# Rescheduling around the two dense projections: transposes of the mixed rows spread over more steps, first two steps of each block interleaved, xT and weight prefetch moved, final norm summed in halves

A Trainium2 kernel in raw Bass, reviewed for correctness before it was run.

## The reference

~~~python
import jax, jax.numpy as jnp
from jax import lax
import numpy as np
D_MODEL = 1024
BATCH = 1
SEQ = 512
DEPTH = 1
D_MIX = D_MODEL
RET_HEADS = 4
RET_WIDTH = D_MIX // 2
RET_HEAD_DIM = RET_WIDTH // RET_HEADS
RET_CHUNK = 128
ROPE_BASE = 10000.0
SGU_GROUPS = 4
SGU_WIDTH = D_MIX - RET_WIDTH
SGU_GROUP_DIM = SGU_WIDTH // SGU_GROUPS
SGU_CHUNK = 128
IN_COLS = 4 * RET_WIDTH + 2 * SGU_WIDTH
N_EXPERT_GROUPS = 4
EXPERTS_PER_GROUP = 8
TOP_K = 2
EXPERT_FF = D_MODEL // 4
ROUTER_BIAS_SCALE = 0.01
EPS = 1e-6
kernel_name = 'hybrid_retention_sgu_hmoe_block'
def rmsnorm(x, gain):
    x32 = x.astype(jnp.float32)
    y = x32 * lax.rsqrt(jnp.mean(x32 * x32, axis=-1, keepdims=True) + EPS)
    return (y * gain.astype(jnp.float32)).astype(x.dtype)
def rotary(x, positions):
    d = x.shape[-1]
    half = d // 2
    inv_freq = ROPE_BASE ** (-jnp.arange(half, dtype=jnp.float32) * 2.0 / d)
    ang = positions.astype(jnp.float32)[:, :, None, None] * inv_freq
    cos, sin = jnp.cos(ang), jnp.sin(ang)
    x32 = x.astype(jnp.float32)
    x1, x2 = x32[..., :half], x32[..., half:]
    return jnp.concatenate([x1 * cos - x2 * sin, x1 * sin + x2 * cos], axis=-1)
def retention(q, k, v, gate, positions, gn_gain):
    out_dtype = gate.dtype
    B, S, _ = q.shape
    H, dh, C = RET_HEADS, RET_HEAD_DIM, RET_CHUNK
    N = S // C
    q = rotary(q.reshape(B, S, H, dh), positions)
    k = rotary(k.reshape(B, S, H, dh), positions) * (dh ** -0.5)
    v = v.reshape(B, S, H, dh).astype(jnp.float32)
    log_gamma = jnp.log(1.0 - 2.0 ** (-5.0 - jnp.arange(H, dtype=jnp.float32)))
    idx = jnp.arange(C, dtype=jnp.float32)
    diff = idx[:, None] - idx[None, :]
    decay_intra = jnp.where(diff >= 0.0,
                            jnp.exp(log_gamma[:, None, None] * jnp.maximum(diff, 0.0)), 0.0)
    qc = q.reshape(B, N, C, H, dh)
    kc = k.reshape(B, N, C, H, dh)
    vc = v.reshape(B, N, C, H, dh)
    scores = jnp.einsum('bnihd,bnjhd->bnhij', qc, kc) * decay_intra
    intra = jnp.einsum('bnhij,bnjhe->bnihe', scores, vc)
    k_decay = jnp.exp(log_gamma[:, None] * (C - 1.0 - idx))
    kv = jnp.einsum('bnjhd,hj,bnjhe->nbhde', kc, k_decay, vc)
    chunk_decay = jnp.exp(log_gamma * C)[None, :, None, None]
    def step(state, kv_n):
        return state * chunk_decay + kv_n, state
    _, state_prev = lax.scan(step, jnp.zeros((B, H, dh, dh), jnp.float32), kv)
    q_decay = jnp.exp(log_gamma[:, None] * (idx + 1.0))
    cross = jnp.einsum('bnihd,nbhde,hi->bnihe', qc, state_prev, q_decay)
    o = (intra + cross).reshape(B, S, H, dh)
    mu = jnp.mean(o, axis=-1, keepdims=True)
    var = jnp.mean(jnp.square(o - mu), axis=-1, keepdims=True)
    o = ((o - mu) * lax.rsqrt(var + EPS)).reshape(B, S, RET_WIDTH) * gn_gain.astype(jnp.float32)
    return (jax.nn.silu(gate.astype(jnp.float32)) * o).astype(out_dtype)
def spatial_gating(u, v, w_s, b_s, norm_gain):
    B, S, _ = u.shape
    G, dg, C = SGU_GROUPS, SGU_GROUP_DIM, SGU_CHUNK
    N = S // C
    v32 = v.astype(jnp.float32).reshape(B, N, C, G, dg)
    v32 = v32 * lax.rsqrt(jnp.mean(v32 * v32, axis=-1, keepdims=True) + EPS)
    v32 = v32 * norm_gain.astype(jnp.float32).reshape(G, dg)
    causal = jnp.tril(jnp.ones((C, C), jnp.float32))
    w = w_s.astype(jnp.float32) * causal
    s = jnp.einsum('gij,bnjgc->bnigc', w, v32) + b_s.astype(jnp.float32).T[None, None, :, :, None]
    out = u.astype(jnp.float32).reshape(B, N, C, G, dg) * s
    return out.reshape(B, S, SGU_WIDTH).astype(u.dtype)
def hierarchical_moe(h, w_rg, b_rg, w_re, b_re, w_gate_up, w_up, w_down):
    B, S, D = h.shape
    T = B * S
    G, E = N_EXPERT_GROUPS, EXPERTS_PER_GROUP
    t = h.reshape(T, D)
    t32 = t.astype(jnp.float32)
    group_logits = t32 @ w_rg.astype(jnp.float32) + b_rg.astype(jnp.float32)
    group_prob = jax.nn.softmax(group_logits, axis=-1)
    gsel = jax.nn.one_hot(jnp.argmax(group_logits, axis=-1), G, dtype=jnp.float32)
    gweight = jnp.sum(group_prob * gsel, axis=-1)
    exp_logits = jnp.einsum('td,gde->tge', t32, w_re.astype(jnp.float32)) + b_re.astype(jnp.float32)
    sel_logits = jnp.sum(exp_logits * gsel[:, :, None], axis=1)
    top_v, top_i = lax.top_k(sel_logits, TOP_K)
    top_w = jax.nn.softmax(top_v, axis=-1)
    ew = jnp.sum(jax.nn.one_hot(top_i, E, dtype=jnp.float32) * top_w[..., None], axis=1)
    gates = (gweight[:, None] * gsel)[:, :, None] * ew[:, None, :]
    y = jnp.zeros((T, D), jnp.float32)
    for g in range(G):
        a = jnp.einsum('td,edf->tef', t, w_gate_up[g])
        b = jnp.einsum('td,edf->tef', t, w_up[g])
        act = jax.nn.silu(a) * b * gates[:, g, :, None].astype(a.dtype)
        y = y + jnp.einsum('tef,efd->td', act, w_down[g]).astype(jnp.float32)
    return y.reshape(B, S, D).astype(h.dtype)
def setup_inputs(seed: int = 0) -> dict:
    key = jax.random.key(seed)
    ks = jax.random.split(key, 17)
    G, E, F = N_EXPERT_GROUPS, EXPERTS_PER_GROUP, EXPERT_FF
    nrm = jax.random.normal
    return {
        'x': nrm(ks[0], (BATCH, SEQ, D_MODEL), jnp.float32),
        'positions': jnp.broadcast_to(jnp.arange(SEQ, dtype=jnp.int32), (BATCH, SEQ)),
        'norm_mix_gain': 1.0 + 0.02 * nrm(ks[1], (DEPTH, D_MODEL), jnp.float32),
        'w_in': nrm(ks[2], (DEPTH, D_MODEL, IN_COLS), jnp.float32) * D_MODEL ** -0.5,
        'ret_gn_gain': 1.0 + 0.02 * nrm(ks[3], (DEPTH, RET_WIDTH), jnp.float32),
        'sgu_norm_gain': 1.0 + 0.02 * nrm(ks[4], (DEPTH, SGU_WIDTH), jnp.float32),
        'sgu_w': nrm(ks[5], (DEPTH, SGU_GROUPS, SGU_CHUNK, SGU_CHUNK), jnp.float32) * SGU_CHUNK ** -0.5,
        'sgu_b': 1.0 + 0.1 * nrm(ks[6], (DEPTH, SGU_GROUPS, SGU_CHUNK), jnp.float32),
        'w_out': nrm(ks[7], (DEPTH, D_MIX, D_MODEL), jnp.float32) * D_MIX ** -0.5,
        'norm_ffn_gain': 1.0 + 0.02 * nrm(ks[8], (DEPTH, D_MODEL), jnp.float32),
        'w_router_group': nrm(ks[9], (DEPTH, D_MODEL, G), jnp.float32) * D_MODEL ** -0.5,
        'b_router_group': ROUTER_BIAS_SCALE * nrm(ks[10], (DEPTH, G), jnp.float32),
        'w_router_expert': nrm(ks[11], (DEPTH, G, D_MODEL, E), jnp.float32) * D_MODEL ** -0.5,
        'b_router_expert': ROUTER_BIAS_SCALE * nrm(ks[12], (DEPTH, G, E), jnp.float32),
        'w_expert_gate_up': nrm(ks[13], (DEPTH, G, E, D_MODEL, F), jnp.float32) * D_MODEL ** -0.5,
        'w_expert_up': nrm(ks[14], (DEPTH, G, E, D_MODEL, F), jnp.float32) * D_MODEL ** -0.5,
        'w_expert_down': nrm(ks[15], (DEPTH, G, E, F, D_MODEL), jnp.float32) * F ** -0.5,
        'final_norm_gain': 1.0 + 0.02 * nrm(ks[16], (D_MODEL,), jnp.float32),
    }
def reference(x, positions, norm_mix_gain, w_in, ret_gn_gain, sgu_norm_gain, sgu_w, sgu_b, w_out,
              norm_ffn_gain, w_router_group, b_router_group, w_router_expert, b_router_expert,
              w_expert_gate_up, w_expert_up, w_expert_down, final_norm_gain):
    R, U = RET_WIDTH, SGU_WIDTH
    splits = [R, 2 * R, 3 * R, 4 * R, 4 * R + U]
    for l in range(DEPTH):
        h = rmsnorm(x, norm_mix_gain[l])
        proj = h @ w_in[l]
        q, k, v, gate, u, vs = jnp.split(proj, splits, axis=-1)
        ret = retention(q, k, v, gate, positions, ret_gn_gain[l])
        sgu = spatial_gating(jax.nn.gelu(u, approximate=False), jax.nn.gelu(vs, approximate=False),
                             sgu_w[l], sgu_b[l], sgu_norm_gain[l])
        x = x + jnp.concatenate([ret, sgu], axis=-1) @ w_out[l]
        x = x + hierarchical_moe(rmsnorm(x, norm_ffn_gain[l]), w_router_group[l], b_router_group[l],
                                 w_router_expert[l], b_router_expert[l], w_expert_gate_up[l],
                                 w_expert_up[l], w_expert_down[l])
    return rmsnorm(x, final_norm_gain)
_drawn_inputs = setup_inputs
def setup_inputs(seed=0):
    import zlib
    import numpy as np
    out = dict(_drawn_inputs(seed))
    spreads = {}
    factors = {'ret_gn_gain': 8.933,
     'sgu_norm_gain': 11.403,
     'b_router_group': 11.735,
     'b_router_expert': 18.801,
     'final_norm_gain': 8.176,
     'norm_ffn_gain': 2.748}
    for name, (base, spread) in spreads.items():
        noise = np.random.default_rng([zlib.crc32(name.encode()), seed]).standard_normal(out[name].shape)
        drawn = base * np.exp(spread * noise) if base else spread * noise
        out[name] = __import__('jax').numpy.asarray(drawn.astype(out[name].dtype))
    for name, factor in factors.items():
        out[name] = (out[name] * factor).astype(out[name].dtype)
    return out
~~~

## The kernel before

This version passed the check below.

Parts that the change does not touch are left out, as marked.

~~~python
from contextlib import ExitStack
import numpy as np
import concourse.bass as bass
from concourse import mybir
P = 128
F32 = mybir.dt.float32
F32R = mybir.dt.float32r
F16 = mybir.dt.float16
I32 = mybir.dt.int32
U32 = mybir.dt.uint32
ALU = mybir.AluOpType
ACT = mybir.ActivationFunctionType
AX = mybir.AxisListType.X
D = 1024
S = 512
NT = S // P
ND = D // P
H = 4
DH = 128
HALF = DH // 2
R = H * DH
NB_IN = 6
NB = NB_IN + 2
G = 4
EPG = 8
NE = G * EPG
FF = 256
NF = FF // P
TOPK = 2
WIN = 64
RANKS = S
NWIN = RANKS // WIN
UNUSED = 2048
NPAIR = NE // 2
GATE_STEP = 2.0 ** 11
SUMS = 2 * NT
BY_POOL = 1
EARLY_SUMS = 6
EPS = 1e-6
ROPE_BASE = 10000.0
NEG = -3.0e38
MAGIC = 1.5 * 2.0 ** 23
PI_BELOW = 3.1415925
TWO_PI = (6.28125, 4059 * 2.0 ** -21, 2 * np.pi - 6.28125 - 4059 * 2.0 ** -21)
RAW = 4
RING = 6
GP = RING // 2
NGROUP = NPAIR // GP
LAST = NPAIR - GP * (NGROUP - 1)
SMALL = 16 * 14
BLOCK_COL = [1, 0, 2, 5, 4, 3]
KB, QB, VB, VSB, UB, GB = range(6)
STEPS = [(b, k) for b in range(NB_IN) for k in range(ND)] + \
        [(NB_IN + c, k) for c in range(2) for k in (4, 5, 6, 7, 0, 1, 2, 3)]
NSTEP = len(STEPS)
C_ID, C_CAUSAL = 0, 128
C_QD, C_KD, C_CD, C_FREQ, C_I32, C_EPS = 256, 260, 264, 268, 332, 364
C_N = 368
H_BEFORE, H_ONES, H_PLACE, H_BASE, H_TOKEN, H_NUMBER = 0, 128, 256, 384, 416, 420
H_N = H_NUMBER + S
# ... lines 61 to 80 left out
class Banks:
# ... lines 82 to 93 left out
    def wait_free(self, eng, item):
        i, before = self.turn(item)
        if before:
            eng.wait_ge(self.read[i], before)
    def wait_full(self, eng, item):
        i, before = self.turn(item)
        eng.wait_ge(self.full[i], before + 1)
    def wait_read(self, eng, item):
        i, before = self.turn(item)
        eng.wait_ge(self.read[i], before + 1)
class Chain:
    def __init__(self, eng, sem):
# ... lines 106 to 111 left out
INPUTS = ["x", "positions", "norm_mix_gain", "w_in", "ret_gn_gain", "sgu_norm_gain", "sgu_w", "sgu_b",
# ... lines 113 to 116 left out
def build(nc, A, out):
    ctx = ExitStack()
    with ctx:
# ... lines 120 to 128 left out
        def psum(name):
            return ctx.enter_context(nc.psum_tensor("ps_" + name, [P, 512], F32))
        def sem(name):
            return ctx.enter_context(nc.semaphore(name))
        KiB = 1024
        const = sb("const", [P, C_N])
        consth = sb("consth", [P, H_N], F16)
        gmix = sb("gmix", [P, ND])
        gffn = sb("gffn", [P, ND])
        gffn_s = sb("gffn_s", [P, ND])
        bsgu = sb("bsgu", [P, G])
        brt = sb("brt", [P, NE + G])
        wrt = sb("wrt", [P, ND, NE + G])
        pos_i = sb("pos_i", [P, NT], I32)
        pos_f = sb("pos_f", [P, NT])
        stat = sb("stat", [P, 3 * 3, NT])
        half_ss = sb("half_ss", [P, 3, NT])
        gnstat = sb("gnstat", [P, NT, H, 6])
        gnaggr = sb("gnaggr", [P, NT, H, 2])
        gnrs = sb("gnrs", [P, 2, NT, H])
        vss = sb("vss", [P, 3, NT, G])
        actT = sb("actT", [P, NF, P])
        silu_g = sb("silu_g", [P, FF])
        acts = sb("acts", [P, FF])
        crowded = sb("crowded", [P, 1], I32)
        most = sb("most", [P, 1])
        gsub = sb("gsub", [P, NT, G])
        esub = sb("esub", [P, NT])
        e2 = sb("e2", [P, NT])
# ... lines 158 to 177 left out
        values = sb("values", [P, TOPK, NT, 4], F16)
        rest = sb("rest", [P, TOPK, NT])
        scaled = sb("scaled", [P, 2, TOPK, NT])
        row_of = sb("row_of", [P, GP, 1], I32)
        summed = sb("summed", [P, GP, 4])
        token_of = sb("token_of", [P, 1])
        gate_rest = sb("gate_rest", [P, 1])
        gate_of = sb("gate_of", [P, 1])
        used = sb("used", [P, NT, TOPK])
        spread_to = place("spread_to", [P, S], F32R, at["next"])
        at["next"] += 2 * KiB
        root_loaded = sb("root_loaded", [P, 1])
        x = sb("x", [P, NT, D])
        arena = at["next"]
        w_raw = place("w_raw", [P, RAW, R], F32, arena)
        w_hi = place("w_hi", [P, RAW, R], F32R, arena + 8 * KiB)
        w_lo = place("w_lo", [P, RAW, R], F32R, arena + 16 * KiB)
        xs = [place(f"xs{i}", [P, D], F32, arena + at_kib * KiB) for i, at_kib in enumerate((0, 20, 16))]
        hx = place("hx", [P, NT, D], F32, arena + 4 * KiB)
        xsT = place("xsT", [P, ND, P], F32, arena + 4 * KiB)
        y_hi = place("y_hi", [P, D], F32R, arena + 8 * KiB)
        y_lo = place("y_lo", [P, D], F32R, arena + 12 * KiB)
        at["next"] = arena + 24 * KiB
        ring = at["next"]
        slot_size = 24 * KiB
        wgu = [place(f"wgu{i}", [P, ND, 2, FF], F32, ring + slot_size * i) for i in range(RING)]
        wd = [place(f"wd{i}", [P, NF, D], F32, ring + slot_size * i + 16 * KiB) for i in range(RING)]
        rows = ring + slot_size
# ... lines 206 to 210 left out
        grow = place("grow", [P, NT, R], F32, rows + 40 * KiB)
        urow = place("urow", [P, NT, R], F32, rows + 48 * KiB)
        vsrow = place("vsrow", [P, NT, R], F32, rows + 56 * KiB)
        state = place("state", [P, 2, H, DH], F32, rows + 64 * KiB)
        scT = place("scT", [P, 2, H, DH], F32, rows + 68 * KiB)
        hrow = place("hrow", [P, 2, D], F32, rows + 32 * KiB)
        rot = place("rot", [P, 2, 2, H, DH], F32, rows + 40 * KiB)
        qrow = place("qrow", [P, NT, H, DH], F32, rows + 48 * KiB)
        vsq = place("vsq", [P, NT, G, P], F32, rows + 48 * KiB)
        junk = place("junk", [P, D], F32, rows + 56 * KiB)
        wsraw = place("wsraw", [P, G, P], F32, rows + 60 * KiB)
        ang = place("ang", [P, 2, 2, NT, HALF], F32, rows)
        xT = place("xT", [P, ND, S], F32, rows + 48 * KiB)
        wide = place("wide", [P, R], F32, rows + 114 * KiB)
        hT_hi = place("hT_hi", [P, ND, S], F32R, rows + 72 * KiB)
        hT_lo = place("hT_lo", [P, ND, S], F32R, rows + 88 * KiB)
        mT_hi = place("mT_hi", [P, ND, S], F32R, rows + 72 * KiB)
        mT_lo = place("mT_lo", [P, ND, S], F32R, rows + 88 * KiB)
        trig = place("trig", [P, 2, NT, HALF], F32, rows + 104 * KiB)
        sg_row = place("sg_row", [P, R], F32, rows + 106 * KiB)
        gn_row = place("gn_row", [P, R], F32, rows + 108 * KiB)
        wT = place("wT", [P, G, P], F32, rows + 110 * KiB)
        kvt = place("kvt", [P, H, DH], F32, rows + 112 * KiB)
        outrow = place("outrow", [P, NT, D], F32, ring)
        junk2 = place("junk2", [P, D], F32, ring + 16 * KiB)
        at["next"] = ring + RING * slot_size
        assert base + at["next"] <= nc.sbuf_usable_end, (base + at["next"], nc.sbuf_usable_end)
# ... lines 238 to 240 left out
        hx_rows = nc.dram_tensor("hx_rows", [S, D], F32).ap()
# ... lines 242 to 250 left out
        s_step = sem("dense_step_done")
        s_ss = sem("squares_summed")
        s_sd = sem("deviation_made")
        s_h = sem("normalised_rows_made")
# ... lines 255 to 331 left out
        g_prep = sem("general_preparation_steps")
        s_rstd2 = sem("final_scale_made")
        s_scaled = sem("final_rows_scaled")
        s_out = [sem(f"rows_finished{t}") for t in range(NT)]
        s_turn = sem("indirect_queue_turn")
# ... lines 337 to 344 left out
        for t in range(NT):
            main.add(("logits", t))
        main.add(("ranks",))
        beside = [(-1, ("hT", t, half)) for t in range(NT) for half in range(2)]
        beside += [(2, ("wT",))]
        beside += [(12 + t, ("kT", t)) for t in range(NT)]
        beside += [(20 + t, ("qT", t)) for t in range(NT)]
        for n in range(NT):
            beside += [(28 + 3 * n, ("scores", n)), (30 + 3 * n, ("o", n))]
            if n < NT - 1:
                beside += [(28 + 3 * n, ("kv", n))]
        beside += [(41 + t, ("gating", t)) for t in range(NT)]
        beside += [(47, ("mT", t, 1)) for t in range(NT)]
        beside += [(49, ("mT", t, 0)) for t in range(NT)]
        beside += [(58 + t, ("xT", t, 0)) for t in range(NT)]
        beside += [(NSTEP - 1, ("logits", t, 0)) for t in range(2)]
        beside += [(NSTEP, ("xT", t, 1)) for t in range(2)]
        beside += [(NSTEP, ("logits", 0, 1)), (NSTEP, ("xT", 2, 1)), (NSTEP, ("logits", 1, 1)),
                   (NSTEP, ("xT", 3, 1))]
        beside += [(NSTEP, ("logits", t, half)) for t in (2, 3) for half in range(2)]
        beside += [(NSTEP, ("ranks",))]
        beside.sort(key=lambda entry: entry[0])
        aux = Banks(bk[6:], s_auxf, s_auxr)
        early = Banks(bk[2:6], s_earlyf, s_earlyr)
        for _, item in beside:
            if item[0] == "hT":
                early.add(item)
            elif item[0] not in ("logits", "ranks"):
                aux.add(item)
        def banks_of(item):
# ... lines 375 to 378 left out
        causal = const[:, C_CAUSAL:C_CAUSAL + P]
        before = consth[:, H_BEFORE:H_BEFORE + P]
        ones = consth[:, H_ONES:H_ONES + P]
        def along(ap, n):
# ... lines 383 to 410 left out
        NUMBERS = NF * P
        sum_bank = [bk[4], bk[5]]
        half_bank = [bk[6], bk[7]]
        def wait_step(eng, g):
            if g % ND == ND - 1:
                main.wait_full(eng, (STEPS[g][0], NT - 1))
            else:
                eng.wait_ge(s_step, g + 1 - g // ND)
        def tokens(t):
            return slice(t * P, (t + 1) * P)
# ... lines 421 to 423 left out
        def _(sp):
            for t in range(NT):
                sp.dma_start(x[:, t, :], A["x"][0, tokens(t), :]).then_inc(s_x[t], 16)
            def gate(slot, e, sem):
                sp.dma_start(wgu[slot][:, :, 0, :], one(w_gate, e)).then_inc(sem, 16)
            def up(slot, e, sem):
                sp.dma_start(wgu[slot][:, :, 1, :], one(w_up, e)).then_inc(sem, 16)
            def gate_up(slot, e, sem):
                gate(slot, e, sem)
                up(slot, e, sem)
            def down(slot, e, sem):
                sp.dma_start(wd[slot][:], one(w_down, e)).then_inc(sem, 16)
            for g, (b, k) in enumerate(STEPS):
# ... lines 437 to 444 left out
                if g == 8:
                    gate_up(0, 0, s_wgu[0])
                    down(0, 0, s_wd[0])
                if g == 57:
                    aux.wait_read(sp, ("mT", NT - 2, 0))
                    aux.wait_read(sp, ("mT", NT - 1, 0))
                    gate(1, 1, s_wgu[0])
                if g == 58:
                    up(1, 1, s_wgu[0])
                if g == 59:
                    down(1, 1, s_wd[0])
                if g == 60:
                    gate(2, 2, s_wgu[1])
                if g == 61:
                    up(2, 2, s_wgu[1])
            down(2, 2, s_wd[1])
            down(3, 3, s_wd[1])
            main.wait_full(sp, (NB - 1, NT - 1))
            gate_up(4, 4, s_wgu[2])
            down(4, 4, s_wd[2])
            for t in range(NT):
                sp.wait_ge(s_hx, t + 1)
                sp.dma_start(hx_rows[tokens(t), :], hx[:, t, :]).then_inc(s_hxout, 16)
            gate(5, 5, s_wgu[2])
            sp.wait_ge(s_xs[0], 16)
            main.wait_full(sp, ("logits", NT - 1))
            gate_up(3, 3, s_wgu[1])
            up(5, 5, s_wgu[2])
            down(5, 5, s_wd[2])
            def group(r, pairs):
                for q in range(pairs):
                    e = r * RING + (2 * q + RING)
                    at_least(sp, s_gu, r, GP, q + 1)
                    for i in range(2):
                        gate_up(2 * q + i, e + i, s_wgu[q])
                    at_least(sp, s_down, r, 2 * GP, 2 * q + 2)
                    for i in range(2):
                        down(2 * q + i, e + i, s_wd[q])
            group(0, GP)
            with sp.Fori(1, NGROUP - 1) as r:
                group(r, GP)
            group(NGROUP - 1, LAST - GP)
            sp.wait_ge(s_down, 2 * NPAIR)
            with if_crowded(sp):
                gate_up(0, 0, g_w)
                down(0, 0, g_w)
                with sp.Fori(1, NE) as e:
                    sp.wait_ge(g_down, e * (2 * NWIN))
                    gate_up(0, e, g_w)
                    down(0, e, g_w)
            for t in range(NT):
                sp.wait_ge(s_out[t], 1)
                sp.dma_start(out[0, tokens(t), :], outrow[:, t, :]).then_inc(s_stored, 16)
            sp.wait_ge(s_stored, 16 * NT)
        @block.scalar
        def _(act):
            act.dma_start(const[:], A["constants"]).then_inc(s_const, 16)
            act.dma_start(gmix[:], A["norm_mix_gain"].rearrange("a (k p) -> p (a k)", p=P),
                          allow_slow_non_contiguous=True).then_inc(s_gmix, 16)
            def sum_squares(t, kind, scratch):
                if kind + t:
                    act.wait_ge(s_ss, NT * (kind // 2) + t)
                act.activation(scratch, x[:, t, :], ACT.Square,
                               accum_out=stat[:, 3 * kind, t:t + 1]).then_inc(s_ss, 1)
            def half_squares(t, half):
                if NT * half + t:
                    act.wait_ge(s_hss, NT * half + t)
                act.activation(wide[:], x[:, t, half * R:(half + 1) * R], ACT.Square,
                               accum_out=half_ss[:, half, t:t + 1]).then_inc(s_hss, 1)
            def deviation(kind, t, squares, bias):
                act.activation(stat[:, 3 * kind + 1, t], squares, ACT.Sqrt, scale=1.0 / D, bias=bias
                               ).then_inc(s_sd, 1)
            eps = const[:, C_EPS:C_EPS + 1]
            def w_high(g):
                b, k = STEPS[g]
                act.wait_ge(s_raw[g % RAW], 16 * (g // RAW + 1))
                if g >= RAW:
                    wait_step(act, g - RAW)
                    act.wait_ge(s_wlo, g - RAW + 1)
                act.activation(w_hi[:, g % RAW, :], w_raw[:, g % RAW, :], ACT.Copy,
                               scale=gmix[:, k:k + 1] if b < NB_IN else 1.0).then_inc(s_whi, 1)
            def read_aux(item, dst):
                aux.wait_full(act, item)
                act.activation(dst, heads(aux.bank(item)), ACT.Copy).then_inc(aux.done(item), 1)
            def transposed_high(name, dst, t, half):
                item = (name, t, half)
                banks_of(item).wait_full(act, item)
                act.activation(dst[:, half_rows(half), tokens(t)], heads(banks_of(item).bank(item)),
                               ACT.Copy).then_inc(s_thi, 1)
            def rows(b, dst, func):
                for t in range(NT):
# ... lines 536 to 538 left out
            for t in range(NT):
                act.wait_ge(s_x[t], 16)
                sum_squares(t, 0, junk[:])
                act.wait_ge(s_const, 16)
                act.wait_ge(s_ss, t + 1)
                deviation(0, slice(t, t + 1), stat[:, 0, t:t + 1], eps)
                if t:
# ... lines 546 to 552 left out
            for g in range(2, NSTEP):
# ... lines 554 to 561 left out
                if g == 27:
                    rows(VB, vrow[:].rearrange("p t h d -> p t (h d)"), ACT.Copy)
                if g >= 34 and (g - 34) % 3 == 0 and (g - 34) // 3 < NT:
                    n = (g - 34) // 3
                    read_aux(("o", n), orow[:, n])
                if g == 35:
                    rows(VSB, vsrow, ACT.Gelu)
                if g == 38:
                    act.wait_ge(s_vss, 1)
                    act.activation(vss[:, 1], vss[:, 0], ACT.Sqrt, scale=1.0 / P,
                                   bias=const[:, C_EPS:C_EPS + 1]).then_inc(s_vsd, 1)
                if g == 43:
                    rows(UB, urow, ACT.Gelu)
                if g == 46:
                    act.wait_ge(s_gnv, 1)
                    act.activation(gnrs[:, 0], gnaggr[:, :, :, 1], ACT.Sqrt,
                                   bias=const[:, C_EPS:C_EPS + 1]).then_inc(s_gnd, 1)
                if g == 51:
                    for t in range(NT):
                        transposed_high("mT", mT_hi, t, 1)
                    rows(GB, grow, ACT.Silu)
                if g == 52:
                    for t in range(NT):
                        transposed_high("mT", mT_hi, t, 0)
                if g == 61:
                    for t in range(NT):
                        main.wait_read(act, (NB - 2, t))
                        half_squares(t, 0)
                    act.activation(root_loaded[:], eps, ACT.Sqrt)
                if g in (62, 63):
                    read_aux(("xT", g - 62, 0), xT[:, half_rows(0), tokens(g - 62)])
            for t in (2, 3):
                read_aux(("xT", t, 0), xT[:, half_rows(0), tokens(t)])
            act.wait_ge(s_hbias, 1)
            for t in range(NT):
                main.wait_read(act, (NB - 1, t))
                half_squares(t, 1)
                read_aux(("xT", t, 1), xT[:, half_rows(1), tokens(t)])
                act.wait_ge(s_hss, NT + t + 1)
                deviation(1, slice(t, t + 1), half_ss[:, 1, t:t + 1], half_ss[:, 2, t:t + 1])
            act.wait_ge(s_rstd, 1)
            main.wait_full(act, (NB - 1, NT - 1))
            for t in range(NT):
                act.activation(hx[:, t, :], x[:, t, :], ACT.Copy, scale=stat[:, 5, t:t + 1]
                               ).then_inc(s_hx, 1)
            act.wait_ge(s_arg, 1)
# ... lines 608 to 613 left out
            def gated_high(r, q):
                for c in range(2):
                    at_least(act, s_down, r, 2 * GP, 2 * q + c + 1)
                    act.activation(y_hi[:, c * R:(c + 1) * R], down_bank[c][:, :], ACT.Copy,
                                   scale=gate_of[:, 0:1]).then_inc(s_yhi, 1)
            def group(r, pairs):
                for q in range(pairs):
# ... lines 621 to 623 left out
            group_loop(act, group)
            with if_crowded(act):
                with act.Fori(0, NE * NWIN) as n:
                    act.wait_ge(g_gu, n + 1)
                    act.activation(silu_g[0:WIN, :], gate_up_bank[0:WIN, 0:FF], ACT.Silu
                                   ).then_inc(g_silu, 1)
                    for c in range(2):
                        act.wait_ge(g_down, n * 2 + (c + 1))
                        act.activation(y_hi[0:WIN, c * R:(c + 1) * R], down_bank[c][0:WIN, :], ACT.Copy,
                                       scale=gate_of[0:WIN, 0:1]).then_inc(g_yhi, 1)
                act.wait_ge(g_added, SUMS * NE * NWIN)
            for t in range(NT):
                act.wait_ge(s_added, SUMS * (NPAIR - 1) + NT + t + 1)
                sum_squares(t, 2, junk2[:])
                act.wait_ge(s_ss, NT + t + 1)
                deviation(2, slice(t, t + 1), stat[:, 6, t:t + 1], eps)
                if t < BY_POOL:
                    act.wait_ge(s_rstd2, t + 1)
                    act.activation(outrow[:, t, :], x[:, t, :], ACT.Copy, scale=stat[:, 8, t:t + 1]
                                   ).then_inc(s_scaled, 1)
        @block.gpsimd
        def _(pool):
            own = Chain(pool, c_pool)
            def load(dst, src, slow=False):
                pool.dma_start(dst, src, allow_slow_non_contiguous=slow).then_inc(s_small, 16)
            pool.dma_start(wsraw[:], A["sgu_w"].rearrange("a g i j -> i (a g) j")).then_inc(s_sgw, 16)
            load(pos_i[:], A["positions"].rearrange("a (t p) -> p (a t)", p=P), slow=True)
            load(bsgu[:], A["sgu_b"].rearrange("a g i -> i (a g)"), slow=True)
            load(sg_row[:], A["sgu_norm_gain"][0].partition_broadcast(P))
            load(gn_row[:], A["ret_gn_gain"][0].partition_broadcast(P))
            load(gffn[:], A["norm_ffn_gain"].rearrange("a (k p) -> p (a k)", p=P), slow=True)
            load(gffn_s[:], A["norm_ffn_gain"].rearrange("a (p k) -> p (a k)", p=P))
# ... lines 656 to 722 left out
            with if_crowded(pool):
                pool.wait_ge(s_added, SUMS * NPAIR)
                with pool.Fori(0, NE * NWIN) as n:
                    pool.wait_ge(g_rowof, n + 1)
# ... lines 727 to 730 left out
            for t in range(BY_POOL):
                pool.wait_ge(s_scaled, t + 1)
                pool.tensor_tensor(outrow[:, t, :], outrow[:, t, :], gain_row[:], ALU.mult
                                   ).then_inc(s_out[t], 1)
        @block.vector
        def _(dve):
# ... lines 737 to 857 left out
            for g in range(4, NSTEP):
# ... lines 859 to 879 left out
                if g == 39:
# ... lines 881 to 883 left out
                    for t in range(NT):
                        dve.tensor_tensor(vsrow4[:, t], vsrow4[:, t], spread(vss[:, 2, t, :], P),
                                          ALU.mult).then_inc(s_vn, 1)
                for t, step in enumerate((45, 46, 47, 48)):
                    if g == step:
                        gate_tokens(t)
                if g == 49:
                    dve.wait_ge(s_gnd, 1)
                    own(dve.reciprocal(gnrs[:, 1], gnrs[:, 0]))
                    own.settle()
                    for n in range(NT):
                        for h in range(H):
                            row = orow[:, n, h, :]
                            ins = dve.tensor_scalar(row, row, gnaggr[:, n, h, 0:1],
                                                    gnrs[:, 1, n, h:h + 1], ALU.subtract, ALU.mult)
                        ins.then_inc(s_on, 1)
                if g == 51:
                    for t in range(NT):
                        transposed_low("mT", mT_hi, mT_lo, t, 1)
                    for t in range(NT):
                        main.wait_read(dve, (GB, t))
                        dve.wait_ge(s_og, t + 1)
                        dve.tensor_tensor(grow[:, t, :], grow[:, t, :], orow_flat[:, t, :], ALU.mult
                                          ).then_inc(s_mix, 1)
                if g == 52:
                    for t in range(NT):
                        transposed_low("mT", mT_hi, mT_lo, t, 0)
                if g == 59:
                    residual(0)
            dve.wait_ge(s_hss, NT)
            dve.tensor_scalar(half_ss[:, 2], half_ss[:, 0], 1.0 / D, EPS, ALU.mult, ALU.add
                              ).then_inc(s_hbias, 1)
            residual(1)
            rstd(1, slice(0, NT), 2 * NT).then_inc(s_rstd, 1)
            dve.wait_ge(s_rstd, 1)
            for t in range(NT):
# ... lines 920 to 990 left out
            def numbers(i, width, row, read):
# ... lines 992 to 994 left out
                dve.tensor_copy(summed[0:width, i, :], got).then_inc(read, 1)
            def current(i, wait, width, part, gate):
                dve.tensor_scalar(token_of[0:width, :], summed[0:width, i, 0:1], float(UNUSED),
                                  None, ALU.add)
# ... lines 999 to 1002 left out
                dve.scalar_tensor_tensor(gate_of[0:width, :], gate_rest[0:width, :],
                                         1 / GATE_STEP, summed[0:width, i, 1:2], ALU.mult, ALU.add
                                         ).then_inc(gate, 1)
            def pair_numbers(r, q):
                at_least(dve, s_ids, r, GP, q + 1)
# ... lines 1008 to 1052 left out
            def add(i, sem):
                c, t = divmod(i, NT)
                to = x[:, t, c * R:(c + 1) * R]
                dve.tensor_tensor(to, sum_bank[i % 2][:, :], to, ALU.add).then_inc(sem, 1)
            def add_pair(r, q, first=0, last=SUMS):
                for i in range(first, last):
                    at_least(dve, s_sum, r, SUMS * GP, SUMS * q + i + 1)
# ... lines 1060 to 1082 left out
            with if_crowded(dve):
                prep = Chain(dve, g_prep)
                dve.wait_ge(s_added, SUMS * NPAIR)
                prep(dve.scalar_tensor_tensor(used[:], eid[:], -float(RANKS), place_of[:],
                                              ALU.mult, ALU.add))
# ... lines 1088 to 1094 left out
                with dve.Fori(0, NE * NWIN) as n:
# ... lines 1096 to 1109 left out
                    dve.tensor_tensor(acts[0:WIN, :], silu_g[0:WIN, :], gate_up_bank[0:WIN, FF:2 * FF],
                                      ALU.mult).then_inc(g_act, 1)
                    dve.wait_ge(g_at, n + 1)
                    dve.tensor_copy(actT[:], act_bank[:, 0:NF * P].rearrange("p (j w) -> p j w", j=NF)
                                    ).then_inc(g_actT, 1)
                    for c in range(2):
                        dve.wait_ge(g_yhi, n * 2 + (c + 1))
                        gated_low(c, WIN, g_ylo)
                    for i in range(SUMS):
                        dve.wait_ge(g_sum, n * SUMS + (i + 1))
                        add(i, g_added)
            dve.wait_ge(s_gain, 16)
            for t in range(NT):
                rstd(2, slice(t, t + 1), 2 * NT + t + 1).then_inc(s_rstd2, 1)
                if t >= BY_POOL:
                    dve.wait_ge(s_rstd2, t + 1)
                    dve.scalar_tensor_tensor(outrow[:, t, :], x[:, t, :], rstd_of(2, t), gain_row[:],
                                             ALU.mult, ALU.mult).then_inc(s_out[t], 1)
        @block.tensor
        def _(pe):
            def transposes(item, chunks, last=None):
                for i, chunk in enumerate(chunks):
                    ins = pe.transpose(banks_of(item).bank(item)[:, i * P:(i + 1) * P], chunk, ident)
                ins.then_inc(banks_of(item).filled(item), 1)
            def every_kth(row, half):
                cols = row[:].rearrange("p (q k) -> p k q", k=ND)
                return [cols[:, 4 * half + i, :] for i in range(4)]
            def head_products(item, left, right):
# ... lines 1138 to 1141 left out
            def do(item):
# ... lines 1143 to 1145 left out
                if name == "hT":
                    t, half = at
                    pe.wait_ge(s_h, t + 1)
                    transposes(item, [hrow[:, t % 2, (4 * half + i) * P:(4 * half + i + 1) * P]
                                      for i in range(4)])
                elif name == "wT":
                    pe.wait_ge(s_sgw, 16)
                    transposes(item, [wsraw[:, g, :] for g in range(G)])
# ... lines 1154 to 1195 left out
                elif name == "xT":
                    t, half = at
                    main.wait_read(pe, (NB - 2 + half, t))
                    transposes(item, [x[:, t, (4 * half + i) * P:(4 * half + i + 1) * P]
                                      for i in range(4)])
                elif name == "logits":
                    t, half = at
                    if half == 0:
                        main.wait_free(pe, ("logits", t))
                        pe.wait_ge(s_wrt, 1)
                    aux.wait_read(pe, ("xT", t, half))
                    dst = main.bank(("logits", t))[:, 0:NE + G]
                    for k in range(4 * half, 4 * half + 4):
                        ins = pe.matmul(dst, xT[:, k, tokens(t)], wrt[:, k, :],
                                        start=(k == 0), stop=(k == ND - 1))
                    if half:
                        ins.then_inc(main.filled(("logits", t)), 1)
                elif name == "ranks":
                    main.wait_free(pe, item)
                    pe.wait_ge(s_pick, 1)
                    for t in range(NT):
                        dst = main.bank(item)[:, t * NE:(t + 1) * NE]
                        pe.matmul(dst, ones, consth[:, H_BASE:H_BASE + NE], start=True, stop=False)
                        for c in range(t + 1):
                            pe.matmul(dst, before if c == t else ones, picked[:, c, :],
                                      start=False, stop=(c == t))
                    for c in range(NT):
                        ins = pe.matmul(main.bank(item)[:, NT * NE:(NT + 1) * NE], ones,
                                        picked[:, c, :], start=(c == 0), stop=(c == NT - 1))
                    ins.then_inc(main.filled(item), 1)
            def step(g):
                b, k = STEPS[g]
                high, low = (hT_hi, hT_lo) if b < NB_IN else (mT_hi, mT_lo)
                first, last = g % ND == 0, g % ND == ND - 1
                pe.wait_ge(s_wlo, g + 1)
                for t in range(NT):
                    if g == NB_IN * ND or g == NB_IN * ND + 4:
                        aux.wait_read(pe, ("mT", t, int(g == NB_IN * ND)))
                    if first:
                        main.wait_free(pe, (b, t))
                    dst = main.bank((b, t))[:, :]
                    slot = g % RAW
                    pe.matmul(dst, high[:, k, tokens(t)], w_hi[:, slot, :], start=first, stop=False)
                    pe.matmul(dst, high[:, k, tokens(t)], w_lo[:, slot, :], start=False, stop=False)
                    ins = pe.matmul(dst, low[:, k, tokens(t)], w_hi[:, slot, :],
                                    start=False, stop=last)
                    if last:
                        ins.then_inc(main.filled((b, t)), 1)
                    elif t == NT - 1:
                        ins.then_inc(s_step, 1)
            pe.wait_ge(s_const, 16)
            todo = list(beside)
            for g in range(-1, NSTEP + 1):
                if g == 0:
                    for t in range(NT - 2, NT):
                        for half in range(2):
                            early.wait_read(pe, ("hT", t, half))
                if 0 <= g < NSTEP:
                    step(g)
                while todo and todo[0][0] == g:
                    do(todo.pop(0)[1])
            def row_sums(width, sem):
                for pick in range(TOPK):
                    for t in range(NT):
                        ins = pe.matmul(ids_bank[0:width, NUMBERS:NUMBERS + 4],
                                        onehot[:, pick, t, 0:width], values[:, pick, t, :],
                                        start=(pick + t == 0),
                                        stop=(pick == TOPK - 1 and t == NT - 1))
                ins.then_inc(sem, 1)
            def window_half(xs, half, sem):
                for i, cols in enumerate(every_kth(xs, half)):
                    ins = pe.transpose(half_bank[half][:, i * P:(i + 1) * P], cols, ident)
                ins.then_inc(sem, 1)
            def gate_up(slots, between=lambda k: None):
                for k in range(ND):
                    for i, slot in enumerate(slots):
                        half = slice(i * WIN, (i + 1) * WIN)
                        ins = pe.matmul(gate_up_bank[half, :], xsT[:, k, half],
                                        wgu[slot][:, k].rearrange("p w f -> p (w f)"),
                                        start=(k == 0), stop=(k == ND - 1))
                    if k < ND - 1:
                        between(k)
                return ins
# ... lines 1279 to 1314 left out
            def pair_gate_up(r, q):
# ... lines 1316 to 1330 left out
                if comes(r, q + 1):
                    gate_up((2 * q % RING, 2 * q % RING + 1), between).then_inc(s_gu, 1)
                else:
                    gate_up((2 * q % RING, 2 * q % RING + 1)).then_inc(s_gu, 1)
            def pair_down(r, q):
                if comes(r, q + 1) and (not isinstance(r, int) or r + q):
# ... lines 1337 to 1359 left out
            with if_crowded(pe):
                pe.wait_ge(s_added, SUMS * NPAIR)
                with pe.Fori(0, NE) as e:
                    with pe.Fori(0, NWIN) as w:
# ... lines 1364 to 1370 left out
                        pe.wait_ge(g_w, e * 48 + 48)
                        gate_up((0,)).then_inc(g_gu, 1)
                        pe.wait_ge(g_act, n + 1)
                        transposed_acts(g_at)
# ... lines 1375 to 1378 left out
                        for i in range(SUMS):
                            if i >= 2:
                                pe.wait_ge(g_added, n * SUMS + (i - 1))
                            token_sums(i, WIN, g_sum)
                        pe.wait_ge(g_added, n * SUMS + SUMS)
def kernel(**inputs):
    from concourse import bacc
# ... lines 1386 to 1390 left out
    A = {n[3:]: nc.dram_tensor(n, a.shape, mybir.dt.from_np(a.dtype), kind="ExternalInput").ap()
         for n, a in arrays.items()}
    out = nc.dram_tensor("out", (1, S, D), F32, kind="ExternalOutput").ap()
# ... lines 1394 to 1397 left out
~~~

## The change

The change aims to shorten stalls at block boundaries and at the tail of the kernel. The transposes of the mixed rows are issued two token chunks at a time, and those of half 1 are also read so, and the tensor engine runs the first two steps of each block on chunks 0–1 before chunks 2–3, so that it need not wait at once for the previous block's banks. The final norm sums the squares of each half row as soon as that half has received its last expert sum, with the square-root table loaded in advance.

~~~diff
--- before.py
+++ after.py
@@ -141,9 +141,9 @@
         wrt = sb("wrt", [P, ND, NE + G])
         pos_i = sb("pos_i", [P, NT], I32)
         pos_f = sb("pos_f", [P, NT])
         stat = sb("stat", [P, 3 * 3, NT])
-        half_ss = sb("half_ss", [P, 3, NT])
+        half_ss = sb("half_ss", [P, 6, NT])
         gnstat = sb("gnstat", [P, NT, H, 6])
         gnaggr = sb("gnaggr", [P, NT, H, 2])
         gnrs = sb("gnrs", [P, 2, NT, H])
         vss = sb("vss", [P, 3, NT, G])
@@ -186,8 +186,10 @@
         used = sb("used", [P, NT, TOPK])
         spread_to = place("spread_to", [P, S], F32R, at["next"])
         at["next"] += 2 * KiB
         root_loaded = sb("root_loaded", [P, 1])
+        root_again = sb("root_again", [P, 1])
+        wide = sb("wide", [P, R])
         x = sb("x", [P, NT, D])
         arena = at["next"]
         w_raw = place("w_raw", [P, RAW, R], F32, arena)
         w_hi = place("w_hi", [P, RAW, R], F32R, arena + 8 * KiB)
@@ -219,10 +221,9 @@
         vsq = place("vsq", [P, NT, G, P], F32, rows + 48 * KiB)
         junk = place("junk", [P, D], F32, rows + 56 * KiB)
         wsraw = place("wsraw", [P, G, P], F32, rows + 60 * KiB)
         ang = place("ang", [P, 2, 2, NT, HALF], F32, rows)
-        xT = place("xT", [P, ND, S], F32, rows + 48 * KiB)
-        wide = place("wide", [P, R], F32, rows + 114 * KiB)
+        xT = place("xT", [P, ND, S], F32, rows + 104 * KiB)
         hT_hi = place("hT_hi", [P, ND, S], F32R, rows + 72 * KiB)
         hT_lo = place("hT_lo", [P, ND, S], F32R, rows + 88 * KiB)
         mT_hi = place("mT_hi", [P, ND, S], F32R, rows + 72 * KiB)
         mT_lo = place("mT_lo", [P, ND, S], F32R, rows + 88 * KiB)
@@ -353,10 +354,10 @@
             beside += [(28 + 3 * n, ("scores", n)), (30 + 3 * n, ("o", n))]
             if n < NT - 1:
                 beside += [(28 + 3 * n, ("kv", n))]
         beside += [(41 + t, ("gating", t)) for t in range(NT)]
-        beside += [(47, ("mT", t, 1)) for t in range(NT)]
-        beside += [(49, ("mT", t, 0)) for t in range(NT)]
+        beside += [(46 + t // 2, ("mT", t, 1)) for t in range(NT)]
+        beside += [(49 + t // 2, ("mT", t, 0)) for t in range(NT)]
         beside += [(58 + t, ("xT", t, 0)) for t in range(NT)]
         beside += [(NSTEP - 1, ("logits", t, 0)) for t in range(2)]
         beside += [(NSTEP, ("xT", t, 1)) for t in range(2)]
         beside += [(NSTEP, ("logits", 0, 1)), (NSTEP, ("xT", 2, 1)), (NSTEP, ("logits", 1, 1)),
@@ -457,20 +458,19 @@
                     gate(2, 2, s_wgu[1])
                 if g == 61:
                     up(2, 2, s_wgu[1])
             down(2, 2, s_wd[1])
+            gate_up(3, 3, s_wgu[1])
             down(3, 3, s_wd[1])
             main.wait_full(sp, (NB - 1, NT - 1))
             gate_up(4, 4, s_wgu[2])
             down(4, 4, s_wd[2])
             for t in range(NT):
                 sp.wait_ge(s_hx, t + 1)
                 sp.dma_start(hx_rows[tokens(t), :], hx[:, t, :]).then_inc(s_hxout, 16)
-            gate(5, 5, s_wgu[2])
             sp.wait_ge(s_xs[0], 16)
             main.wait_full(sp, ("logits", NT - 1))
-            gate_up(3, 3, s_wgu[1])
-            up(5, 5, s_wgu[2])
+            gate_up(5, 5, s_wgu[2])
             down(5, 5, s_wd[2])
             def group(r, pairs):
                 for q in range(pairs):
                     e = r * RING + (2 * q + RING)
@@ -505,13 +505,14 @@
                 if kind + t:
                     act.wait_ge(s_ss, NT * (kind // 2) + t)
                 act.activation(scratch, x[:, t, :], ACT.Square,
                                accum_out=stat[:, 3 * kind, t:t + 1]).then_inc(s_ss, 1)
-            def half_squares(t, half):
-                if NT * half + t:
-                    act.wait_ge(s_hss, NT * half + t)
+            def half_squares(t, half, norm=0):
+                before = NT * (2 * norm + half) + t
+                if before:
+                    act.wait_ge(s_hss, before)
                 act.activation(wide[:], x[:, t, half * R:(half + 1) * R], ACT.Square,
-                               accum_out=half_ss[:, half, t:t + 1]).then_inc(s_hss, 1)
+                               accum_out=half_ss[:, 3 * norm + half, t:t + 1]).then_inc(s_hss, 1)
             def deviation(kind, t, squares, bias):
                 act.activation(stat[:, 3 * kind + 1, t], squares, ACT.Sqrt, scale=1.0 / D, bias=bias
                                ).then_inc(s_sd, 1)
             eps = const[:, C_EPS:C_EPS + 1]
@@ -575,11 +576,12 @@
                 if g == 46:
                     act.wait_ge(s_gnv, 1)
                     act.activation(gnrs[:, 0], gnaggr[:, :, :, 1], ACT.Sqrt,
                                    bias=const[:, C_EPS:C_EPS + 1]).then_inc(s_gnd, 1)
+                if g in (50, 51):
+                    for t in (2 * (g - 50), 2 * (g - 50) + 1):
+                        transposed_high("mT", mT_hi, t, 1)
                 if g == 51:
-                    for t in range(NT):
-                        transposed_high("mT", mT_hi, t, 1)
                     rows(GB, grow, ACT.Silu)
                 if g == 52:
                     for t in range(NT):
                         transposed_high("mT", mT_hi, t, 0)
@@ -632,16 +634,21 @@
                         act.activation(y_hi[0:WIN, c * R:(c + 1) * R], down_bank[c][0:WIN, :], ACT.Copy,
                                        scale=gate_of[0:WIN, 0:1]).then_inc(g_yhi, 1)
                 act.wait_ge(g_added, SUMS * NE * NWIN)
             for t in range(NT):
+                act.wait_ge(s_added, SUMS * (NPAIR - 1) + t + 1)
+                half_squares(t, 0, 1)
+            act.activation(root_again[:], eps, ACT.Sqrt)
+            for t in range(NT):
                 act.wait_ge(s_added, SUMS * (NPAIR - 1) + NT + t + 1)
-                sum_squares(t, 2, junk2[:])
-                act.wait_ge(s_ss, NT + t + 1)
-                deviation(2, slice(t, t + 1), stat[:, 6, t:t + 1], eps)
-                if t < BY_POOL:
-                    act.wait_ge(s_rstd2, t + 1)
-                    act.activation(outrow[:, t, :], x[:, t, :], ACT.Copy, scale=stat[:, 8, t:t + 1]
-                                   ).then_inc(s_scaled, 1)
+                half_squares(t, 1, 1)
+                act.wait_ge(s_hbias, 2)
+                act.wait_ge(s_hss, 3 * NT + t + 1)
+                deviation(2, slice(t, t + 1), half_ss[:, 4, t:t + 1], half_ss[:, 5, t:t + 1])
+            for t in range(BY_POOL):
+                act.wait_ge(s_rstd2, t + 1)
+                act.activation(outrow[:, t, :], x[:, t, :], ACT.Copy, scale=stat[:, 8, t:t + 1]
+                               ).then_inc(s_scaled, 1)
         @block.gpsimd
         def _(pool):
             own = Chain(pool, c_pool)
             def load(dst, src, slow=False):
@@ -896,11 +903,12 @@
                             row = orow[:, n, h, :]
                             ins = dve.tensor_scalar(row, row, gnaggr[:, n, h, 0:1],
                                                     gnrs[:, 1, n, h:h + 1], ALU.subtract, ALU.mult)
                         ins.then_inc(s_on, 1)
+                if g in (50, 51):
+                    for t in (2 * (g - 50), 2 * (g - 50) + 1):
+                        transposed_low("mT", mT_hi, mT_lo, t, 1)
                 if g == 51:
-                    for t in range(NT):
-                        transposed_low("mT", mT_hi, mT_lo, t, 1)
                     for t in range(NT):
                         main.wait_read(dve, (GB, t))
                         dve.wait_ge(s_og, t + 1)
                         dve.tensor_tensor(grow[:, t, :], grow[:, t, :], orow_flat[:, t, :], ALU.mult
@@ -1118,8 +1126,11 @@
                     for i in range(SUMS):
                         dve.wait_ge(g_sum, n * SUMS + (i + 1))
                         add(i, g_added)
             dve.wait_ge(s_gain, 16)
+            dve.wait_ge(s_hss, 3 * NT)
+            dve.tensor_scalar(half_ss[:, 5], half_ss[:, 3], 1.0 / D, EPS, ALU.mult, ALU.add
+                              ).then_inc(s_hbias, 1)
             for t in range(NT):
                 rstd(2, slice(t, t + 1), 2 * NT + t + 1).then_inc(s_rstd2, 1)
                 if t >= BY_POOL:
                     dve.wait_ge(s_rstd2, t + 1)
@@ -1222,14 +1233,14 @@
                     for c in range(NT):
                         ins = pe.matmul(main.bank(item)[:, NT * NE:(NT + 1) * NE], ones,
                                         picked[:, c, :], start=(c == 0), stop=(c == NT - 1))
                     ins.then_inc(main.filled(item), 1)
-            def step(g):
+            def step(g, chunks=range(NT)):
                 b, k = STEPS[g]
                 high, low = (hT_hi, hT_lo) if b < NB_IN else (mT_hi, mT_lo)
                 first, last = g % ND == 0, g % ND == ND - 1
                 pe.wait_ge(s_wlo, g + 1)
-                for t in range(NT):
+                for t in chunks:
                     if g == NB_IN * ND or g == NB_IN * ND + 4:
                         aux.wait_read(pe, ("mT", t, int(g == NB_IN * ND)))
                     if first:
                         main.wait_free(pe, (b, t))
@@ -1249,9 +1260,13 @@
                 if g == 0:
                     for t in range(NT - 2, NT):
                         for half in range(2):
                             early.wait_read(pe, ("hT", t, half))
-                if 0 <= g < NSTEP:
+                if 0 <= g < NSTEP and g % ND == 0:
+                    for chunks in (range(0, 2), range(2, NT)):
+                        step(g, chunks)
+                        step(g + 1, chunks)
+                elif 0 <= g < NSTEP and g % ND > 1:
                     step(g)
                 while todo and todo[0][0] == g:
                     do(todo.pop(0)[1])
             def row_sums(width, sem):
~~~

## The check

The check is the build for the chip, then a run in the instruction-level simulator with its race detector on. The run must end, and the outputs must be finite and agree with the reference within bounds. The ways it can end:

A. it passes
B. a data race: two accesses to the same memory (SBUF, PSUM or DRAM) that nothing orders, a PSUM bank conflict among them
C. a semaphore race: a wait that different increments can meet, or an increment or clear that is not ordered with a wait and can change what the wait sees
D. deadlock or hang: instructions wait on each other for ever, whether the build finds the cycle, the simulator stops, or the run times out
E. NaN or inf turns up in an output or on the way
F. wrong values: finite, but they differ from the reference by more than the check allows
G. a read of memory that was never written or still holds another tile's data, or an access out of bounds
H. the build refuses the kernel: no space, an operand or instruction that the hardware rules do not allow, or a check of the builder such as low-precision accumulation
I. the chip stops the program with an error

## The review, before the run

**SBUF moves.**
- xT now covers rows+104..120 KiB, over trig, sg_row, gn_row, wT and kvt. ACT first writes it at g=62. Their last uses lie upstream of `mT(t,0)`, which ACT itself read at g=52. Safe.
- Slot 5 is rows+96..120. `gate_up(5, 5, …)` and `down(5, 5, …)` now both follow `main.wait_full(sp, ("logits", NT - 1))`. Safe.
- `gate_up(3, 3, …)` now lands early on urow and vsrow (rows+48..64). At g==57 SP waited for the reads of `("mT", NT-2, 0)` and `("mT", NT-1, 0)`. These cover both aux banks, and so all gating and mT transposes. Safe.
- s_wgu[1] and s_wgu[2] still receive 64 each.
- `wide` costs 2 KiB more of permanent space. The assert decides, and hidden allocations leave some doubt.

**Interleaved steps.**
- Each (b, t) has its own bank, and its start step still precedes the next. Only t=3 increments s_step, step g before g+1, so `g + 1 - g // ND` holds.
- No beside key is a multiple of 8, so no transpose or head product changes place because of the pairing.
- Step 48, chunks 2–3, needs GB 0 and 1 read (ACT g=51), which needs only step 47. Step 56, chunks 2–3, needs `residual(0)` at DVE g=59, which needs only step 55. No cycle.
- The aux order is unchanged. `mT(2,1)` after step 47 needs the g=50 reads, and those need only step 46. No deadlock.

**Final norm.**
- s_hss runs 8 → 12 → 16. The waits `before` = 8+t and 12+t, DVE's 12 and ACT's 13+t all match.
- s_hbias reaches 2. s_sd reaches 8+t+1, as rstd expects.
- Adds go through column half 0 for every t, then half 1, so `SUMS * (NPAIR - 1) + t + 1` covers the first half of row t.
- Rows 3, 4 and 5 of half_ss are written before they are read. The arithmetic is the same mean of squares.

**mT transposes: the least trusted place.** `mT_hi` and `hT_hi` are both placed at rows+72 KiB with the same shape, and `mT_lo` and `hT_lo` both at rows+88 KiB. So no mT row may be written until the last projection step that reads that hT row has finished. Step 47 is (b=5, k=7). It reads `high[:, 7, tokens(t)]` and `low[:, 7, tokens(t)]` for all four t.

Before, two things protected this. The transposes had key 47, so PE issued them after step 47. ACT read them at g=51, where `w_high(51)` runs `wait_step(act, 47)`, that is `main.wait_full` on (5, 3).

Now `(46 + t // 2, ("mT", t, 1))` puts t=0 and 1 after step 46 and before step 47. A full bank for `mT(0,1)` therefore says nothing about step 47.

ACT reads them at g=50. There `w_high(50)` waits only for its raw weights (`s_raw`), for step 46 (s_step ≥ 47−5 = 42) and s_wlo ≥ 47. `transposed_high` adds only `wait_full` on the aux bank. It then writes rows 4..7 of mT_hi for tokens 0, and next for tokens 1. Row 7 is the very data that PE's step 47 loads for t=0 and t=1.

DVE's `transposed_low` at g=50 follows s_thi and writes mT_lo row 7 in the same way. Nothing shown makes either engine wait for step 47, and the change adds no wait.

The overlap is also likely in time. PE goes from the `mT(1,1)` transpose straight into step 47, while ACT is released by the `mT(0,1)` bank. Chunks 2 and 3 remain safe: they are transposed after step 47 and read at g=51.

A race detector should report the ACT write of mT_hi against the PE read of hT_hi. Without the detector, block GB's gate values for tokens 0–255 could be wrong.

A 7%, B 82%, C 1%, D 2%, E 0%, F 3%, G 1%, H 4%, I 0%.

Forecast: B

## The result

The version failed with a data race.

~~~text
RaceCondition: Single-core race (core 0)
WRITE(sb_mT_hi_149) without proper synchronization with prior op READ(sb_hT_hi_147) which is PE instruction #714, but this WRITE is only synchronized with PE instructions through #708.
Prior Instruction I-3414 :  PE Matmult out=[dt.float32@ps_bank2_set:[[512, 128], [1, 512]]] in=[dt.float32r@sb_w_lo_109_set+1536:[[2048, 128], [1, 512]], dt.float32r@sb_hT_hi_147_set+3584:[[4096, 128], [1, 128]]] start_tensor_calc=False stop_tensor_calc=False tile_size=(128, 128) tile_position=(0, 0) 
Current Instruction I-832 : ACT Activation wait:S[aux_bank_full0]>=13 out=[dt.float32r@sb_mT_hi_149_set+2048:[[4096, 128], [512, 4], [1, 128]]] in=[dt.float32@ps_bank6_set:[[512, 128], [1, 512]], 0, 1, 0] func=ActivationFunctionType.Copy  update:S[transposed_high_made]++1
~~~

## The repair

A later version passed the same check. Against the failing version:

~~~diff
--- before.py
+++ after.py
@@ -571,22 +571,21 @@
                     act.wait_ge(s_vss, 1)
                     act.activation(vss[:, 1], vss[:, 0], ACT.Sqrt, scale=1.0 / P,
                                    bias=const[:, C_EPS:C_EPS + 1]).then_inc(s_vsd, 1)
                 if g == 43:
                     rows(UB, urow, ACT.Gelu)
                 if g == 46:
                     act.wait_ge(s_gnv, 1)
                     act.activation(gnrs[:, 0], gnaggr[:, :, :, 1], ACT.Sqrt,
                                    bias=const[:, C_EPS:C_EPS + 1]).then_inc(s_gnd, 1)
-                if g in (50, 51):
-                    for t in (2 * (g - 50), 2 * (g - 50) + 1):
+                if g == 51:
+                    for t in range(NT):
                         transposed_high("mT", mT_hi, t, 1)
-                if g == 51:
                     rows(GB, grow, ACT.Silu)
                 if g == 52:
                     for t in range(NT):
                         transposed_high("mT", mT_hi, t, 0)
                 if g == 61:
                     for t in range(NT):
                         main.wait_read(act, (NB - 2, t))
                         half_squares(t, 0)
                     act.activation(root_loaded[:], eps, ACT.Sqrt)
@@ -898,22 +897,21 @@
                     dve.wait_ge(s_gnd, 1)
                     own(dve.reciprocal(gnrs[:, 1], gnrs[:, 0]))
                     own.settle()
                     for n in range(NT):
                         for h in range(H):
                             row = orow[:, n, h, :]
                             ins = dve.tensor_scalar(row, row, gnaggr[:, n, h, 0:1],
                                                     gnrs[:, 1, n, h:h + 1], ALU.subtract, ALU.mult)
                         ins.then_inc(s_on, 1)
-                if g in (50, 51):
-                    for t in (2 * (g - 50), 2 * (g - 50) + 1):
+                if g == 51:
+                    for t in range(NT):
                         transposed_low("mT", mT_hi, mT_lo, t, 1)
-                if g == 51:
                     for t in range(NT):
                         main.wait_read(dve, (GB, t))
                         dve.wait_ge(s_og, t + 1)
                         dve.tensor_tensor(grow[:, t, :], grow[:, t, :], orow_flat[:, t, :], ALU.mult
                                           ).then_inc(s_mix, 1)
                 if g == 52:
                     for t in range(NT):
                         transposed_low("mT", mT_hi, mT_lo, t, 0)
                 if g == 59:
~~~

## Which parts matter

Each of these was run through the same check:

- only the part of the repair at lines 580 to 583 (from `if g in (50, 51):`) of the failing version: passed the check
- only the part of the repair at lines 907 to 910 (from `if g in (50, 51):`) of the failing version: failed with a data race, as before

## Why

**The fault.** `mT_hi` and `hT_hi` are two names for the same bytes. Both are placed at `rows + 72 * KiB` with shape `[P, ND, S]`. Writing a row of `mT_hi` is therefore legal only after PE has finished its last read of that row of `hT_hi`. For row 7 that read is step 47, the step (b=5, k=7).

The changed key `(46 + t // 2, ("mT", t, 1))` puts the transposes for t=0 and t=1 after step 46 and before step 47. The changed ACT block `if g in (50, 51):` reads them at g=50. At g=50, `wait_step(act, g - RAW)` concerns step 46 only: `s_step` of at least 46 + 1 − 5 = 42. `transposed_high` then adds a wait for the aux bank to be full. Neither wait covers step 47.

**The message, decoded.**
- The write starts at +2048 = 4·512, with four rows 512 apart. That is rows 4..7 of `mT_hi`, tokens of t=0.
- The prior read is at +3584 = 7·512, row 7 for t=0. Its other operand, `w_lo` at +1536 = 3·512, is slot 3 = 47 % 4. It is the second matmul of step 47 for t=0, and it reads exactly the last of the four rows written.
- `aux_bank_full0` ≥ 13: 24 items precede `("mT", 0, 1)` in `aux` (1 wT, 4 kT, 4 qT, 11 scores, o and kv, 4 gating). It is the thirteenth item on bank 0.
- PE order after step 46 is four transposes for `mT(0,1)`, four for `mT(1,1)`, then step 47. If #708 is the last transpose of the first group, then #709–712 are the second, #713 is high·w_hi and #714 is high·w_lo. That matches the message.

So ACT is ordered behind the transpose that filled its bank, and behind nothing later on PE.

**The repair.** The ACT part moves all four reads back to `if g == 51:`. There `w_high(51)` calls `wait_step(act, 47)`. Since 47 % 8 = 7, this is `main.wait_full` on (5, 3), the last matmul group of step 47. The call of `w_high` at that place lies in lines left out, but the passing run agrees with it. The overwrite is then ordered after every read of `hT_hi` and `hT_lo`. This is a cure, not a silenced check.

The runs of parts decide which lines count. The ACT part alone passed. The DVE part alone failed with a data race, as before, because ACT still wrote `mT_hi` at g=50.

The DVE part is not needed for correctness. `transposed_low` takes `mT_hi` as input and so has to wait for ACT's copy before it writes `mT_lo`; that wait lies in lines left out, but the passing run of the ACT part alone agrees with it. Once ACT is held behind step 47, DVE is held with it, even when its own code stands at g=50.

The early keys 46 and 47 stay in the repaired version. The transposes write only PSUM, so issuing them early overwrites no row of `hT_hi`, and the repaired version passed with them. The interleaved steps, the new place of `xT`, the weight prefetch and the final norm in halves are untouched by the repair, and the repaired version passed with them.

**Not settled.** The one message concerns `hT_hi` at t=0. By the code, t=1 had the same gap in the failing version, and no line printed closes it for the `mT_lo` over `hT_lo` pair, but no message shown names them. What numbers the failing version would have produced is not shown.

## On a chip

By the code the harm could be real: if ACT's copy lands before PE loads row 7 of `hT_hi`, step 47 multiplies mixed rows in place of normalised ones, and block GB comes out wrong for those tokens. The Trainium skill's architecture overview says the engines run independently and that unsynchronised concurrent access to the same memory is a real hazard. No chip run is shown, so which side would win is open.

## The review in hindsight

The review was right in both cause and letter. The deciding step was to treat `mT_hi` and `hT_hi` as one buffer, both at rows+72 KiB, and to ask what proves that step 47 has finished when ACT writes at g=50. It worked out the wait as "s_step ≥ 47−5 = 42". It then saw that a full bank for `mT(0,1)` no longer implies step 47, because that transpose now precedes the step. The tool's read (row 7, t=0) and write (rows 4..7, t=0) are the pair it named.

It also saw why the old code was safe: the key 47 and the `wait_step(act, 47)` inside `w_high(51)`. The repair restores the second of these and leaves the first changed, which was enough.

One small slip: "No beside key is a multiple of 8" is not literally true, because `NSTEP` is 64 and many entries use it. It does no harm, since the pairing is guarded by `0 <= g < NSTEP`.

## What to carry to other kernels

When two names are placed over the same bytes, find the last read of the old name and the exact wait that puts the first write of the new name after it. When a change moves a producer or a consumer to an earlier step, work out again what each remaining wait proves: a full PSUM bank proves nothing about what its engine issues after that fill. A wait made for another purpose, here the reuse of a weight slot at g=51, may be the only guard of an aliased buffer, and it is lost when code moves one step ahead of it.
